# A change to a kernel

A Trainium2 kernel in raw Bass. Each change is traced through the code before it is run; then its result is given, and at the end why.

## The inputs

From the reference program:

~~~python
D_MODEL = 1024
BATCH = 1
SEQ = 512
DEPTH = 1
CHUNK = 64
SB_BLOCK = 128
SB_HEADS = 8
SB_HEAD_DIM = 64
SB_WIDTH = SB_HEADS * SB_HEAD_DIM
RET_HEADS = 8
RET_QK_DIM = 64
RET_V_DIM = 128
RET_QK_WIDTH = RET_HEADS * RET_QK_DIM
RET_V_WIDTH = RET_HEADS * RET_V_DIM
IN_COLS = 3 * SB_WIDTH + 2 * RET_QK_WIDTH + 2 * RET_V_WIDTH
N_BRANCHES = 2
ROPE_BASE = 10000.0
N_GROUPS = 4
EXPERTS_PER_GROUP = 4
N_EXPERTS = N_GROUPS * EXPERTS_PER_GROUP
TOP_K_IN_GROUP = 2
D_FF_EXPERT = 512
EPS = 1e-6
HEAD_DIM = 64
MIX_WIDTH = D_MODEL
N_HEADS_A = (MIX_WIDTH // 2) // HEAD_DIM
N_HEADS_B = (MIX_WIDTH // 2) // HEAD_DIM
D_NOPE = HEAD_DIM
D_ROPE = HEAD_DIM // 2
KV_RANK = 2 * HEAD_DIM
V_DIM = HEAD_DIM
IDX_HEADS = 8
IDX_DIM = HEAD_DIM
TOPK_MAX = 256
Q_BLOCK = 128
DILATED_PATTERNS = ((128, 1), (512, 4), (2048, 16))
CROSS_HEADS = 4
CROSS_HEAD_DIM = D_MODEL // CROSS_HEADS
MEM_TOKENS = 256
D_FF = 4 * D_MODEL
ROPE_THETA = 10000.0
NORM_EPS = 1e-6
_drawn_inputs = setup_inputs
def setup_inputs(seed=0):
    out = dict(first_inputs(seed))
    for name, value in second_inputs(seed + 1).items():
        if name != "x":
            out[name + "_2"] = value
    return out
def setup_inputs(seed=0):
    import zlib
    import numpy as np
    out = dict(_drawn_inputs(seed))
    spreads = {}
    factors = {'b_gate': 3.686,
     'ret_norm_g': 3.066,
     'b_group_router': 3.861,
     'b_expert_router': 4.508,
     'norm_mix_g_2': 3.004,
     'kv_norm_g_2': 8.0,
     'norm_cross_g_2': 8.0,
     'norm_mem_g_2': 8.0,
     'norm_mlp_g_2': 9.664,
     'norm_final_g_2': 7.425}
    for name, (base, spread) in spreads.items():
        noise = np.random.default_rng([zlib.crc32(name.encode()), seed]).standard_normal(out[name].shape)
        drawn = base * np.exp(spread * noise) if base else spread * noise
        out[name] = __import__('jax').numpy.asarray(drawn.astype(out[name].dtype))
    for name, factor in factors.items():
        out[name] = (out[name] * factor).astype(out[name].dtype)
    return out
~~~

## The kernel

This version passes the check below. Parts that the changes do not touch are left out, as marked.

~~~python
import numpy as np
import concourse.bass as bass
from concourse import mybir
F32 = mybir.dt.float32
FR = mybir.dt.float32r
I32 = mybir.dt.int32
U32 = mybir.dt.uint32
ACT = mybir.ActivationFunctionType
ALU = mybir.AluOpType
AX = mybir.AxisListType
P = 128
D = 1024
S = 512
KT = D // P
TB = S // P
HEADS = 8
# ... lines 17 to 21 left out
MEM = 256
# ... lines 23 to 41 left out
LAYERS = [("sb_q", 2), ("sb_k", 2), ("sb_v", 2), ("gate_sb", 4), ("sb_out", 2),
          ("ret_q", 2), ("ret_k", 2), ("ret_v", 4), ("ret_g", 4), ("gate_ret", 4), ("ret_out", 4), ("out", 4),
          ("q_idx", 2), ("k_idx", 1), ("ckv_wi", 1), ("q_nope", 2), ("q_rope", 2), ("k_rope", 1),
          ("q_b", 2), ("k_b", 2), ("v_b", 2), ("out2", 4), ("k_mem", 4), ("v_mem", 4), ("q_cross", 4),
# ... lines 46 to 57 left out
def build(nc, d, stop=None):
# ... lines 59 to 68 left out
    x_hi = at("x_hi", 48, [P, KT, S], FR)
    x_lo = at("x_lo", 64, [P, KT, S], FR)
# ... lines 71 to 77 left out
    before = at("before", 130, [P, P])
# ... lines 79 to 110 left out
        pool.tensor_tensor(w_lo[c % RING][:, :], raw[c % RING][:, :], w_hi[c % RING][:, :].bitcast(F32),
                           ALU.subtract).then_inc(lo_ready, 1)
    def loop(eng, n, body):
        if n == 1:
            body(0)
        else:
            with eng.Fori(0, n) as i:
                body(i)
    def turns(name):
        n = N_OF[name]
        return (n // 2, 2) if n % 2 == 0 else (1, 1)
    def per_chunk(name):
        return TILES_OF.get(name, 2 * N_OF[name]) // N_OF[name]
    def dense_sync(sp, name):
        n, k = turns(name)
        c0 = FIRST_CHUNK[name]
        loop(sp, n, lambda i: [load_chunk(sp, c0 + 4 + b, i) for b in range(k)])
    def dense_pool(pool, name, after=None):
        n, k = turns(name)
        c0 = FIRST_CHUNK[name]
        def body(i):
            for b in range(k):
                if after:
                    after(pool, i, b)
                split_lo(pool, c0 + 2 + b, i)
        loop(pool, n, body)
    def dense_act(act, name, evac=None):
        n, k = turns(name)
        c0, t0, per = FIRST_CHUNK[name], FIRST_TILE[name], per_chunk(name)
        def body(i):
            for b in range(k):
                for m in range(per if evac else 0):
                    j = per * b + m
                    act.wait_ge(tile_done, t0 + 1 + j + k * per * i)
                    act.wait_ge(consts_landed, N_CONSTS)
                    evac(act, i, j, (t0 + j) % 4)
                split_hi(act, c0 + 2 + b, t0 + per * (b + 1), i, k * per * i)
        loop(act, n, body)
    def dense_vector(dve, name, evac):
        n, k = turns(name)
        t0, per = FIRST_TILE[name], per_chunk(name)
        assert n == 1 or (k * per) % 4 == 0
        def body(i):
            for j in range(k * per):
                evac(dve, i, j, (t0 + j) % 4)
        loop(dve, n, body)
    def three_pass(pe, out, lh, ll, rh, rl, first, last):
# ... lines 158 to 164 stand in the diff
            pe.wait_ge(bank_free, t0 + 4)
        def body(i):
            for b in range(k):
                slot = (c0 + b) % RING
                wh = w_hi[slot][:, :].rearrange("p (m k n) -> p m k n", k=kts, n=P)
                wl = w_lo[slot][:, :].rearrange("p (m k n) -> p m k n", k=kts, n=P)
                pe.wait_ge(lo_ready, c0 + b + 1 + k * i)
                for m in range(per):
                    j = per * b + m
# ... lines 174 to 179 stand in the diff
                                            kt == 0, kt == kts - 1)
                        else:
                            mm = three_pass(pe, psum[:, bank, 0:n_tok], wh[:, m, kt, :], wl[:, m, kt, :],
                                            ah[:, kt, 0:n_tok], al[:, kt, 0:n_tok], kt == 0, kt == kts - 1)
                    mm.then_inc(tile_done, 1)
        if between:
            body(0)
            between()
            body(1)
        else:
            loop(pe, n, body)
    n_squared, n_added, n_summed, n_rooted, n_inverted, n_scaled, n_high, n_low = (
        sem("norm_" + x) for x in ("squared", "added", "summed", "rooted", "inverted", "scaled", "high", "low"))
    norms = {"all": 0, "split": 0}
    class Norm:
        def __init__(self, tag, x, gain, temps_kb, n_tok=S, hi=None, lo=None, out=None, bank=0):
            self.x, self.gain, self.n, self.hi, self.lo, self.out, self.bank = x, gain, n_tok, hi, lo, out, bank
            self.u, self.s = norms["all"], KT * norms["split"]
            norms["all"] += 1
            norms["split"] += hi is not None
            self.sq = [at(f"{tag}_sq{b}", temps_kb + 2 * b, [P, n_tok]) for b in range(2)]
            self.sum = at(f"{tag}_sum", temps_kb + 4, [P, n_tok])
            self.rms = at(f"{tag}_rms", temps_kb + 6, [P, n_tok])
            self.rstd = at(f"{tag}_rstd", temps_kb + 8, [P, n_tok])
            self.y = [at(f"{tag}_y{b}", temps_kb + 10 + 2 * b, [P, n_tok]) for b in range(3)] if hi is not None else None
        def wait_scaled(self, eng, n):
            eng.wait_ge(n_scaled, KT * self.u + n)
        def wait_split(self, eng, n=KT):
            eng.wait_ge(n_low, self.s + n)
        def act(self, act, arrived):
            sq0, add0 = KT * self.u, (KT - 1) * self.u
            for kt in range(KT):
                arrived(act, kt)
                if kt >= 2:
                    act.wait_ge(n_added, add0 + kt - 1)
                act.activation(self.sq[kt % 2][:, :], self.x[:, kt, :], ACT.Square).then_inc(n_squared, 1)
            act.wait_ge(n_summed, self.u + 1)
            act.activation(self.rms[:, :], psum[:, self.bank, 0:self.n], ACT.Sqrt, scale=1.0 / D, bias=col("eps"))\
               .then_inc(n_rooted, 1)
            if self.hi is not None:
                for kt in range(KT):
                    act.wait_ge(n_scaled, sq0 + kt + 1)
                    act.activation(self.hi[:, kt, :], self.y[kt % 3][:, :], ACT.Copy).then_inc(n_high, 1)
        def vector(self, dve, arrived):
            sq0, add0 = KT * self.u, (KT - 1) * self.u
            arrived(dve, KT - 1)
            for kt in range(1, KT):
# ... lines 227 to 236 left out
            def low(kt):
                dve.wait_ge(n_high, self.s + kt + 1)
                dve.tensor_tensor(self.lo[:, kt, :], self.y[kt % 3][:, :], self.hi[:, kt, :].bitcast(F32),
                                  ALU.subtract).then_inc(n_low, 1)
            for kt in range(KT):
# ... lines 242 to 246 left out
                if self.hi is not None and kt >= 1:
                    low(kt - 1)
            if self.hi is not None:
                low(KT - 1)
        def pe(self, pe):
            pe.wait_ge(n_added, (KT - 1) * (self.u + 1))
            pe.matmul(psum[:, self.bank, 0:self.n], ones[:, :], self.sum[:, :], start=True, stop=True)\
              .then_inc(n_summed, 1)
# ... lines 255 to 260 left out
    sb_q = at("sb_q", 144, [P, 4, S])
    sb_k = at("sb_k", 152, [P, 4, S])
    sb_v = at("sb_v", 160, [P, TB, S])
    x_landed = [sem(f"x_landed{g}") for g in range(4)]
    norm1 = Norm("norm1", res, "mix", 170, hi=x_hi, lo=x_lo)
    CONSTS = [("ident", ident), ("neg_tri", neg_tri), ("before", before), ("cos64", cos64), ("sin64", sin64),
              ("cos32", cos32), ("sin32", sin32), ("cols", cols)]
    N_CONSTS = 16 * len(CONSTS)
    fills = sem("fills")
    with nc.Block() as block:
        @block.sync
        def _(sp):
            for g in range(4):
                sp.dma_start(res[:, 2 * g:2 * g + 2, :], d["x"][:, 2 * g:2 * g + 2, :]).then_inc(x_landed[g], 16)
            for name, tile in CONSTS:
                sp.dma_start(tile[:, :], d[name]).then_inc(consts_landed, 16)
            for c in range(4):
                load_chunk(sp, c)
            for name in ("sb_q", "sb_k", "sb_v"):
                dense_sync(sp, name)
        @block.gpsimd
        def _(pool):
            pool.memset(ones[:, :], 1.0).then_inc(fills, 1)
            pool.memset(neg_ones[:, :], -1.0).then_inc(fills, 1)
            for c in range(RING):
                split_lo(pool, c)
            for name in ("sb_q", "sb_k", "sb_v"):
                dense_pool(pool, name)
        @block.vector
        def _(dve):
            dve.wait_ge(consts_landed, N_CONSTS)
            norm1.vector(dve, lambda e, kt: [e.wait_ge(x_landed[g], 16) for g in range(4)])
        @block.scalar
        def _(act):
            act.wait_ge(consts_landed, N_CONSTS)
            act.sem_inc(bank_free, 4)
            norm1.act(act, lambda e, kt: e.wait_ge(x_landed[kt // 2], 16))
            for c in range(RING):
                split_hi(act, c, 0)
            dense_act(act, "sb_q", lambda e, i, j, bank: e.activation(
                sb_q[:, j, :], psum[:, bank, :], ACT.Copy, scale=HD ** -0.5).then_inc(bank_free, 1))
            dense_act(act, "sb_k", lambda e, i, j, bank: e.activation(
                sb_k[:, j, :], psum[:, bank, :], ACT.Copy).then_inc(bank_free, 1))
            dense_act(act, "sb_v", lambda e, i, j, bank: e.activation(
                sb_v[:, j % 4, 256 * (j // 4):256 * (j // 4) + 256], psum[:, bank, 0:256], ACT.Copy)
                .then_inc(bank_free, 1))
        @block.tensor
# ... lines 308 to 315 stand in the diff
    zw = [at(f"sb_weight{b}", 178 + 5 * b, [P, SPAN]) for b in range(2)]
    Z = [flat[:, 1536 * b:1536 * b + SPAN] for b in range(2)]
    z_done, a_done, e_done, ln_done, l_done, lm_done, c_done, w_done, wm_done, y_done, y_high, y_low = (
        sem("sb_" + n) for n in ("scores", "abs", "exp", "ln", "softplus", "masked", "logs", "weights",
                                 "weights_masked", "values", "high", "low"))
    def span(j):
        n = S - P * j
        return SEG[n], n
    with nc.Block() as block:
        @block.tensor
        def _(pe):
            pe.wait_ge(bank_free, FIRST_TILE["gate_sb"] + 4)
            def scores(h):
                r = HD * (h % 2)
                if h >= 2:
                    pe.wait_ge(w_done, h - 1)
                for j in range(TB):
                    o, n = span(j)
                    mm = pe.matmul(Z[h % 2][:, o:o + n], sb_k[r:r + HD, h // 2, j * P:(j + 1) * P],
                                   sb_q[r:r + HD, h // 2, j * P:S], start=(j != 3), stop=True, skip_group_check=True)
                mm.then_inc(z_done, 1)
            def logs(h):
                pe.wait_ge(lm_done, h + 1)
                for j in range(TB):
                    o, n = span(j)
                    mm = pe.matmul(Z[h % 2][:, o:o + n], neg_tri[:, :], za[h % 2][:, o:o + n],
                                   start=False, stop=True, skip_group_check=True)
                    for j2 in range(j + 1, TB):
                        o2, n2 = span(j2)
                        mm = pe.matmul(Z[h % 2][:, o + n - n2:o + n], neg_ones[:, :], za[h % 2][:, o2:o2 + n2],
                                       start=False, stop=True, skip_group_check=True)
                mm.then_inc(c_done, 1)
            def values(h):
                r = HD * (h % 2)
                pe.wait_ge(wm_done, h + 1)
                if h >= 4:
                    pe.wait_ge(y_low, (h - 4) // 2 + 1)
                for j in range(TB):
                    o, n = span(j)
                    mm = pe.matmul(psum[r:r + HD, 6 + h // 2 % 2, S - n:S], sb_v[:, j, h * HD:(h + 1) * HD],
                                   zw[h % 2][:, o:o + n], start=(j == 0), stop=(j == TB - 1), skip_group_check=True)
                mm.then_inc(y_done, 1)
            scores(0)
            for h in range(HEADS):
                if h + 1 < HEADS:
                    scores(h + 1)
                logs(h)
# ... lines 363 to 366 left out
        def _(dve):
# ... lines 368 to 371 left out
            def low(p):
                dve.wait_ge(y_high, p + 1)
                dve.tensor_tensor(y_lo[:, p, :], psum[:, 6 + p % 2, :], y_hi[:, p, :].bitcast(F32), ALU.subtract)\
                   .then_inc(y_low, 1)
            for h in range(HEADS):
                softplus(h)
                if h >= 3 and h % 2 == 1:
                    low(h // 2 - 1)
            low(3)
        @block.scalar
        def _(act):
# ... lines 383 to 396 left out
            def high(p):
                act.wait_ge(y_done, 2 * p + 2)
                act.activation(y_hi[:, p, :], psum[:, 6 + p % 2, :], ACT.Copy).then_inc(y_high, 1)
            log1p(0)
            for h in range(HEADS):
# ... lines 402 to 404 left out
                if h >= 3 and h % 2 == 1:
                    high(h // 2 - 1)
            high(3)
# ... lines 408 to 454 left out
    with nc.Block() as block:
# ... lines 456 to 485 left out
        def _(pe):
            dense_pe(pe, "gate_sb", x_hi, x_lo)
            dense_pe(pe, "sb_out", y_hi, y_lo, kts=4)
            dense_pe(pe, "ret_q", x_hi, x_lo)
            dense_pe(pe, "ret_k", x_hi, x_lo)
            dense_pe(pe, "ret_v", x_hi, x_lo, token_major=True)
# ... lines 492 to 501 left out
    with nc.Block() as block:
# ... lines 503 to 543 left out
        def _(dve):
# ... lines 545 to 553 left out
            def norm(h):
# ... lines 555 to 559 left out
            for h in range(HEADS):
                decayed(h)
                if h >= 2:
                    norm(h - 2)
            norm(HEADS - 2)
            norm(HEADS - 1)
# ... lines 566 to 584 left out
    g_mul, g_hi, g_lo, m_add, m_hi, m_lo = (
        sem("mix_" + n) for n in ("gated", "gated_high", "gated_low", "sum", "high", "low"))
    norm2 = Norm("norm2", res, "ffn", 176, out=at("hn", 144, [P, KT, S]))
    hn = norm2.out
    with nc.Block() as block:
# ... lines 590 to 599 left out
        def _(act):
            t0, c0 = FIRST_TILE["ret_g"], FIRST_CHUNK["ret_g"]
            def high(t):
                act.wait_ge(g_mul, t + 1)
                act.activation(y_hi[:, t, :], g_tmp[t % 4][:, :], ACT.Copy).then_inc(g_hi, 1)
            for t in range(KT):
# ... lines 606 to 611 left out
                if t >= 1:
                    high(t - 1)
            high(KT - 1)
# ... lines 615 to 618 left out
            for t in range(KT):
                act.wait_ge(m_add, t + 1)
                act.activation(x_hi[:, t, :], mix[:, t, :], ACT.Copy).then_inc(m_hi, 1)
# ... lines 622 to 626 left out
        def _(dve):
# ... lines 628 to 640 left out
            def mix_low(t):
                dve.wait_ge(m_hi, t + 1)
                dve.tensor_tensor(x_lo[:, t, :], mix[:, t, :], x_hi[:, t, :].bitcast(F32), ALU.subtract).then_inc(m_lo, 1)
# ... lines 644 to 661 left out
        def _(pe):
            dense_pe(pe, "ret_g", x_hi, x_lo)
            dense_pe(pe, "gate_ret", x_hi, x_lo, drain=False)
            pe.wait_ge(g_lo, KT)
            dense_pe(pe, "ret_out", y_hi, y_lo)
            pe.wait_ge(m_lo, KT)
            dense_pe(pe, "out", x_hi, x_lo)
# ... lines 669 to 997 left out
    norm3 = Norm("norm3", res, "mix2", 154, hi=x_hi, lo=x_lo, bank=5)
# ... lines 999 to 1069 left out
    with nc.Block() as block:
# ... lines 1071 to 1189 left out
        def _(pe):
            dense_pe(pe, "q_idx", x_hi, x_lo)
            dense_pe(pe, "k_idx", x_hi, x_lo)
# ... lines 1193 to 1197 left out
            for kt in range(KT):
                mm = three_pass(pe, psum[:, t0 % 4, :], wh[:, 0, kt, :], wl[:, 0, kt, :], x_hi[:, kt, :], x_lo[:, kt, :],
                                kt == 0, kt == KT - 1)
            mm.then_inc(tile_done, 1)
            for q in range(TB):
                for kt in range(KT):
                    tok = slice(q * P, (q + 1) * P)
                    out = psum[:, (t0 + 1) % 4, q * HEADS:(q + 1) * HEADS]
                    pe.matmul(out, x_hi[:, kt, tok], wh[:, 1, kt, 0:HEADS], start=(q == 0 and kt == 0), stop=False,
                              skip_group_check=True)
                    pe.matmul(out, x_hi[:, kt, tok], wl[:, 1, kt, 0:HEADS], start=False, stop=False,
                              skip_group_check=True)
                    mm = pe.matmul(out, x_lo[:, kt, tok], wh[:, 1, kt, 0:HEADS], start=False, stop=(kt == KT - 1),
# ... lines 1211 to 1224 left out
            dense_pe(pe, "q_nope", x_hi, x_lo)
# ... lines 1226 to 1240 left out
            for name in ("q_rope", "k_rope", "q_b", "k_b"):
                dense_pe(pe, name, x_hi, x_lo)
            dense_pe(pe, "v_b", x_hi, x_lo, token_major=True)
    if stop == "proj":
        return dump(nc, d, sem, [(q_lat, 0, 8)])
    A_HEADS = 2 * HEADS
# ... lines 1247 to 1256 left out
    with nc.Block() as block:
# ... lines 1258 to 1262 left out
        def _(pe):
# ... lines 1264 to 1268 left out
                    o = SEG[n]
                    out, q = Z[h % 2][:, o:o + n], slice(qt * P, (qt + 1) * P)
                    if h < HEADS:
                        r = 32 * (h % 4)
                        parts = [(q_lat[:, h, q], c_kv[:, 0:n]), (q_r[r:r + 32, h // 4, q], k_r[r:r + 32, 0:n])]
                    else:
                        r, g = 32 * (h % 4), 2 * (h % HEADS // 4)
                        parts = [(q_b[r:r + 32, g + half, q], k_b[r:r + 32, g + half, 0:n]) for half in range(2)]
                    for k, (lhs, rhs) in enumerate(parts):
                        mm = pe.matmul(out, lhs, rhs, start=(k == 0 and qt != 0), stop=(k == 1), skip_group_check=True)
                mm.then_inc(s_done, 1)
            def transposes(h):
                pe.wait_ge(s_norm, h + 1)
                for j in range(TB):
                    o, n = span(j)
                    for qt in range(j, TB):
                        src = SEG[P * (qt + 1)] + P * j
                        dst = o + P * (qt - j)
                        mm = pe.transpose(Z[h % 2][:, dst:dst + P], score[h % 2][:, src:src + P], ident[:, :])
                mm.then_inc(t_done, 1)
            def values(h):
                r = HD * (h % 2)
                pe.wait_ge(t_read, h + 1)
                if h < HEADS:
                    if h >= 1:
                        pe.wait_ge(ol_read, h)
                    out = psum[:, 6, :]
                else:
                    out = psum[r:r + HD, 7, :]
                    if h % 2 == 0:
                        pe.wait_ge(av_low, h // 2)
                for j in range(TB):
                    o, n = span(j)
                    lhs = c_tok[:, j, :] if h < HEADS else v_b[:, j, (h % HEADS) * HD:(h % HEADS + 1) * HD]
                    mm = pe.matmul(out[:, S - n:S], lhs, prob_t[h % 2][:, o:o + n], start=(j == 0), stop=(j == TB - 1),
                                   skip_group_check=True)
                mm.then_inc(ol_done if h < HEADS else av_done, 1)
            def from_latents(h):
                r = HD * (h % 2)
                pe.wait_ge(ol_read, h + 1)
                if h % 2 == 0 and h >= 2:
                    pe.wait_ge(av_low, h // 2)
                pe.matmul(psum[r:r + HD, 7, :], w_uv[:, h, :], o_lat[h % 2][:, :], start=True, stop=True)\
                  .then_inc(av_done, 1)
            pe.wait_ge(bank_free, FIRST_TILE["out2"] + 4)
            pe.wait_ge(a_in, 32)
            scores(0)
# ... lines 1316 to 1327 stand in the diff
                dve.wait_ge(av_high, p + 1)
                dve.tensor_tensor(y_lo[:, p, :], psum[:, 7, :], y_hi[:, p, :].bitcast(F32), ALU.subtract)\
                   .then_inc(av_low, 1)
            def softmax(h):
                b = h % 2
                scale = (HD + 32) ** -0.5 if h < HEADS else HD ** -0.5
                dve.wait_ge(s_done, h + 1)
                if h >= 2:
                    dve.wait_ge(t_done, h - 1)
                if h == HEADS:
                    dve.wait_ge(a_in, 32)
                link(dve, dve.tensor_tensor(score[b][:, :], Z[b], (bias if h < HEADS else dil_bias)[:, :], ALU.add))
                for qt in range(TB):
                    n = P * (qt + 1)
                    ins = dve.tensor_reduce(smax[b][:, qt:qt + 1], score[b][:, SEG[n]:SEG[n] + n], AX.X, ALU.max)
                link(dve, ins)
                dve.tensor_scalar(snmax[b][:, :], smax[b][:, :], -scale, None, ALU.mult).then_inc(s_read, 1)
            def normalise(h):
                b = h % 2
                dve.wait_ge(s_exp, h + 1)
                link(dve, dve.reciprocal(sinv[b][:, :], ssum[b][:, :]))
                for qt in range(TB):
                    n = P * (qt + 1)
                    ins = dve.tensor_scalar(score[b][:, SEG[n]:SEG[n] + n], score[b][:, SEG[n]:SEG[n] + n],
                                            sinv[b][:, qt:qt + 1], None, ALU.mult)
# ... lines 1353 to 1363 stand in the diff
            def high(p):
                act.wait_ge(av_done, 2 * p + 2)
                act.activation(y_hi[:, p, :], psum[:, 7, :], ACT.Copy).then_inc(av_high, 1)
            def exp(h):
                b = h % 2
                scale = (HD + 32) ** -0.5 if h < HEADS else HD ** -0.5
                act.wait_ge(s_read, h + 1)
                for qt in range(TB):
                    n = P * (qt + 1)
                    ins = act.activation(score[b][:, SEG[n]:SEG[n] + n], score[b][:, SEG[n]:SEG[n] + n], ACT.Exp,
                                         bias=snmax[b][:, qt:qt + 1], scale=scale, accum_out=ssum[b][:, qt:qt + 1])
                ins.then_inc(s_exp, 1)
            def copy_t(h):
                act.wait_ge(t_done, h + 1)
                if h >= 2:
                    act.wait_ge(ol_done, min(h - 1, HEADS))
                if h - 2 >= HEADS:
                    act.wait_ge(av_done, h - 1)
                act.activation(prob_t[h % 2][:, :], Z[h % 2], ACT.Copy).then_inc(t_read, 1)
            def copy_latents(h):
                act.wait_ge(ol_done, h + 1)
                if h >= 2:
                    act.wait_ge(av_done, h - 1)
# ... lines 1387 to 1399 stand in the diff
    m_high = at("mem_hi", 144, [P, KT, MEM], FR)
    m_low = at("mem_lo", 152, [P, KT, MEM], FR)
    mem = at("mem", 176, [P, KT, MEM])
    norm_mem = Norm("norm_mem", mem, "mem", 184, n_tok=MEM, hi=m_high, lo=m_low, bank=5)
    norm_cross = Norm("norm_cross", res, "cross", 160, hi=x_hi, lo=x_lo, bank=4)
    norm_mlp = Norm("norm_mlp", res, "mlp", 160, hi=x_hi, lo=x_lo, bank=4)
    qc = at("q_cross", 160, [P, KT, S])
    kc = at("k_cross", 176, [P, KT, MEM])
    vc = at("v_cross", 184, [P, MEM // P, D])
    cs = [at(f"cross_score{b}", 144 + 4 * b, [P, TB, MEM]) for b in range(2)]
    ct = [at(f"cross_prob_t{b}", 152 + 4 * b, [P, MEM // P, S]) for b in range(2)]
    cmx, cnm, csm, cin = ([at(f"{n}{b}", 192 + (4 * i + b) / 32, [P, TB]) for b in range(2)]
                          for i, n in enumerate(("cmax", "cnmax", "csum", "cinv")))
    mem_landed, cs_done, cs_max, cs_exp, cs_norm, ct_done2, ct_read2, cv_done, cv_high, cv_low = (
        sem("cross_" + n) for n in ("mem", "scores", "max", "exp", "normed", "probs_t", "probs_t_read", "values",
                                    "values_high", "values_low"))
    def add_residual(dve, name):
        t0 = FIRST_TILE[name]
        for t in range(KT):
            dve.wait_ge(tile_done, t0 + t + 1)
            dve.tensor_tensor(res[:, t, :], res[:, t, :], psum[:, (t0 + t) % 4, :], ALU.add).then_inc(bank_free, 1)
    with nc.Block() as block:
        names = ("out2", "k_mem", "v_mem", "q_cross", "o_cross")
        @block.sync
        def _(sp):
            sp.dma_start(mem[:, :, :], d["mem"]).then_inc(mem_landed, 16)
            for name in names:
                dense_sync(sp, name)
        @block.gpsimd
        def _(pool):
            for name in names:
                dense_pool(pool, name)
        @block.scalar
        def _(act):
            norm_mem.act(act, lambda e, kt: e.wait_ge(mem_landed, 16))
            dense_act(act, "out2")
            norm_cross.act(act, lambda e, kt: e.wait_ge(bank_free, FIRST_TILE["out2"] + kt + 5))
            dense_act(act, "k_mem", lambda e, i, j, bank: e.activation(
                kc[:, bass.ds(4 * i + j, 1), :], psum[:, bank:bank + 1, 0:MEM], ACT.Copy).then_inc(bank_free, 1))
            dense_act(act, "v_mem", lambda e, i, j, bank: e.activation(
                vc[:, j % 2, bass.ds(512 * i + 256 * (j // 2), 256)], psum[:, bank, 0:256], ACT.Copy)
                .then_inc(bank_free, 1))
            dense_act(act, "q_cross", lambda e, i, j, bank: e.activation(
                qc[:, bass.ds(4 * i + j, 1), :], psum[:, bank:bank + 1, :], ACT.Copy).then_inc(bank_free, 1))
            def exp(h):
                act.wait_ge(cs_max, h + 1)
                for q in range(TB):
# ... lines 1447 to 1450 left out
            def copy_t(h):
                act.wait_ge(ct_done2, h + 1)
                if h >= 2:
                    act.wait_ge(cv_done, 2 * (h - 1))
                act.activation(ct[h % 2][:, :, :].rearrange("p m n -> p (m n)"), flat[:, 2048:3072], ACT.Copy)\
                   .then_inc(ct_read2, 1)
            def high(t):
                act.wait_ge(cv_done, t + 1)
                act.activation(y_hi[:, t, :], psum[:, 6 + t % 2, :], ACT.Copy).then_inc(cv_high, 1)
            exp(0)
            for h in range(CH_HEADS):
                if h + 1 < CH_HEADS:
                    exp(h + 1)
                copy_t(h)
                high(2 * h)
                high(2 * h + 1)
            dense_act(act, "o_cross")
            norm_mlp.act(act, lambda e, kt: e.wait_ge(bank_free, FIRST_TILE["o_cross"] + kt + 5))
        @block.vector
        def _(dve):
            norm_mem.vector(dve, lambda e, kt: None)
            add_residual(dve, "out2")
            dve.wait_ge(bank_free, FIRST_TILE["out2"] + KT + 4)
            norm_cross.vector(dve, lambda e, kt: None)
            def top(h):
                b = h % 2
                dve.wait_ge(cs_done, h + 1)
                link(dve, dve.tensor_reduce(cmx[b][:, :], flat[:, 1024 * b:1024 * b + 1024]
                                            .rearrange("p (q n) -> p q n", n=MEM), AX.X, ALU.max))
                dve.tensor_scalar(cnm[b][:, :], cmx[b][:, :], -CH_DIM ** -0.5, None, ALU.mult).then_inc(cs_max, 1)
            def normalise(h):
                b = h % 2
                dve.wait_ge(cs_exp, h + 1)
                link(dve, dve.reciprocal(cin[b][:, :], csm[b][:, :]))
                dve.tensor_tensor(cs[b][:, :, :], cs[b][:, :, :], wide(cin[b][:, :], [P, TB, MEM], 2), ALU.mult)\
                   .then_inc(cs_norm, 1)
            def low(t):
                dve.wait_ge(cv_high, t + 1)
                dve.tensor_tensor(y_lo[:, t, :], psum[:, 6 + t % 2, :], y_hi[:, t, :].bitcast(F32), ALU.subtract)\
                   .then_inc(cv_low, 1)
            top(0)
            for h in range(CH_HEADS):
                if h + 1 < CH_HEADS:
                    top(h + 1)
                normalise(h)
                if h >= 1:
                    low(2 * h - 2)
                    low(2 * h - 1)
            low(KT - 2)
            low(KT - 1)
            add_residual(dve, "o_cross")
            dve.wait_ge(bank_free, FIRST_TILE["o_cross"] + KT + 4)
            norm_mlp.vector(dve, lambda e, kt: None)
# ... lines 1504 to 1514 stand in the diff
                if h >= 2:
                    pe.wait_ge(cs_exp, h - 1)
                for q in range(TB):
                    for half in range(2):
                        mm = pe.matmul(flat[:, 1024 * b + 256 * q:1024 * b + 256 * (q + 1)],
                                       qc[:, 2 * h + half, q * P:(q + 1) * P], kc[:, 2 * h + half, :],
                                       start=(half == 0 and q % 2 == 0), stop=(half == 1), skip_group_check=True)
                mm.then_inc(cs_done, 1)
            def transposes(h):
                pe.wait_ge(cs_norm, h + 1)
                if h >= 1:
                    pe.wait_ge(ct_read2, h)
                for m in range(MEM // P):
                    for q in range(TB):
                        mm = pe.transpose(psum[:, 4 + m, q * P:(q + 1) * P], cs[h % 2][:, q, m * P:(m + 1) * P], ident[:, :])
                mm.then_inc(ct_done2, 1)
            def values(h):
                pe.wait_ge(ct_read2, h + 1)
                for half in range(2):
                    if h >= 1:
                        pe.wait_ge(cv_low, 2 * h - 1 + half)
                    for m in range(MEM // P):
                        o = CH_DIM * h + P * half
                        mm = pe.matmul(psum[:, 6 + half, :], vc[:, m, o:o + P], ct[h % 2][:, m, :], start=(m == 0),
                                       stop=(m == 1))
                    mm.then_inc(cv_done, 1)
            scores(0)
            for h in range(CH_HEADS):
                if h + 1 < CH_HEADS:
                    scores(h + 1)
                transposes(h)
                values(h)
            pe.wait_ge(cv_low, KT)
            dense_pe(pe, "o_cross", y_hi, y_lo)
            norm_mlp.pe(pe)
    if stop == "cross":
        return dump(nc, d, sem, [(res, 0, 8)])
    G = 4
    f_hi = [y_hi, at("f_hi", 144, [P, KT, S], FR)]
    f_lo = [y_lo, at("f_lo", 160, [P, KT, S], FR)]
    f_relu = [at(f"f_relu{b}", 176 + 2 * b, [P, S]) for b in range(4)]
    f_sq = [at(f"f_sq{b}", 196 + 2 * b, [P, S]) for b in range(2)]
    norm_end2 = Norm("norm_end2", res, "final", 184, out=res, bank=4)
    f_squared, f_high, f_low, stored = sem("mlp_squared"), sem("mlp_high"), sem("mlp_low"), sem("stored")
    ORDER = [n for n, _ in LAYERS[-2 * G:]]
    LAST = ORDER[-1]
    with nc.Block() as block:
# ... lines 1562 to 1570 left out
        def _(pool):
            for name in ORDER[:-1]:
                dense_pool(pool, name)
            for b in range(RING):
                split_lo(pool, FIRST_CHUNK[LAST] + 2 + b)
        @block.scalar
        def _(act):
            for name in ORDER:
                t0, c0, g = FIRST_TILE[name], FIRST_CHUNK[name], int(name[-1])
                if name[:2] == "up":
                    for t in range(KT):
                        act.wait_ge(tile_done, t0 + t + 1)
                        if KT * g + t >= 4:
                            act.wait_ge(f_squared, KT * g + t - 3)
                        act.activation(f_relu[t % 4][:, :], psum[:, (t0 + t) % 4, :], ACT.Relu).then_inc(bank_free, 1)
                        act.wait_ge(bank_free, t0 + t + 5)
                        act.activation(f_hi[g % 2][:, t, :], f_relu[t % 4][:, :], ACT.Square).then_inc(f_high, 1)
                        if t % 2 == 1:
                            split_hi(act, c0 + 2 + t // 2, t0 + t + 1)
                elif name != LAST:
                    dense_act(act, name)
                else:
                    for b in range(RING):
                        split_hi(act, c0 + 2 + b, t0 + 2 * (b + 1))
            norm_end2.act(act, lambda e, kt: e.wait_ge(bank_free, FIRST_TILE[LAST] + kt + 5))
        @block.vector
        def _(dve):
            def low(g, t):
                dve.wait_ge(f_high, KT * g + t + 1)
                dve.wait_ge(f_squared, KT * g + t + 1)
                dve.tensor_tensor(f_lo[g % 2][:, t, :], f_sq[t % 2][:, :], f_hi[g % 2][:, t, :].bitcast(F32),
                                  ALU.subtract).then_inc(f_low, 1)
            for name in ORDER:
                t0, g = FIRST_TILE[name], int(name[-1])
                if name[:2] == "up":
                    for t in range(KT):
                        dve.wait_ge(bank_free, t0 + t + 5)
                        if KT * g + t >= 2:
                            dve.wait_ge(f_low, KT * g + t - 1)
                        dve.tensor_tensor(f_sq[t % 2][:, :], f_relu[t % 4][:, :], f_relu[t % 4][:, :], ALU.mult)\
                           .then_inc(f_squared, 1)
                        if t >= 1:
                            low(g, t - 1)
                    low(g, KT - 1)
                else:
                    add_residual(dve, name)
            dve.wait_ge(bank_free, FIRST_TILE[LAST] + KT + 4)
# ... lines 1618 to 1624 stand in the diff
                    dense_pe(pe, name, x_hi, x_lo)
                else:
                    pe.wait_ge(f_low, KT * (g + 1))
                    dense_pe(pe, name, f_hi[g % 2], f_lo[g % 2])
            norm_end2.pe(pe)
def dump(nc, d, sem, what):
    s = sem("dumped")
    with nc.Block() as block:
        @block.sync
        def _(sp):
            for i, (t, o, n) in enumerate(what):
                ap = t[:, 0:n, :]
                sp.dma_start(d["out"][:, o:o + n, :], ap if t.dtype == F32 else ap.bitcast(F32)).then_inc(s, 16)
            sp.wait_ge(s, 16 * len(what))
def _chunks(w, kts=KT):
    k, n = w.shape
    per = CHUNK_COLS // (kts * P)
    w = w.reshape(kts, P, n // (per * P), per, P)
    return np.ascontiguousarray(w.transpose(2, 1, 3, 0, 4)).reshape(-1, P, CHUNK_COLS)
def _halves(width, heads, first):
    c = np.arange(width * heads).reshape(heads, 2, width // 2) + first * width
    return [c[:, 0].ravel(), c[:, 1].ravel()]
def _pad(w, n):
    return np.concatenate([w, np.zeros((w.shape[0], n - w.shape[1]), w.dtype)], axis=1)
def _cols(g):
    return np.asarray(g).reshape(-1, P).T
def _layout(v):
    a = {k: np.asarray(x) for k, x in v.items()}
    w_in, w_in2 = a["w_in"][0], a["w_in_2"][0]
    rope_half = [np.concatenate(_halves(HD, 4, 0)), np.concatenate(_halves(HD, 4, 4))]
    rh = np.concatenate(rope_half)
    o = np.cumsum([0, 512, 512, 512, 512, 512, 1024, 1024])
    wg, wd, wu = a["w_gate"][0], a["w_down_2"][0], a["w_up_2"][0]
    o2 = np.cumsum([0, 512, 256, 128, 32, 512, 64, 8, 512, 512, 512])
    r = np.arange(256).reshape(8, 32)
    swapped = np.concatenate([r[:, 16:], r[:, :16]], axis=1)
    qr = np.concatenate([r[:4].ravel(), swapped[:4].ravel(), r[4:].ravel(), swapped[4:].ravel()])
    kr = np.concatenate([np.tile(r[0], 4), np.tile(swapped[0], 4)])
    ki = np.concatenate([np.tile(np.arange(32), 4), np.tile(np.arange(32, 64), 4)])
    wkv = a["w_kv_cross_2"][0]
    parts = {
        "sb_q": w_in[:, o[0]:o[1]], "sb_k": w_in[:, o[1]:o[2]], "sb_v": w_in[:, o[2]:o[3]],
        "gate_sb": wg[:, :D], "sb_out": a["w_sb_out"][0],
        "ret_q": w_in[:, o[3] + rh], "ret_k": w_in[:, o[4] + rh], "ret_v": w_in[:, o[5]:o[6]],
        "ret_g": w_in[:, o[6]:o[7]], "gate_ret": wg[:, D:], "ret_out": a["w_ret_out"][0], "out": a["w_out"][0],
        "q_nope": w_in2[:, o2[0]:o2[1]], "q_rope": w_in2[:, o2[1] + qr], "k_rope": w_in2[:, o2[3] + kr],
        "ckv_wi": _pad(np.concatenate([w_in2[:, o2[2]:o2[3]], w_in2[:, o2[6]:o2[7]]], axis=1), 256),
        "q_idx": w_in2[:, o2[4] + rh], "k_idx": w_in2[:, o2[5] + ki],
        "q_b": w_in2[:, o2[7] + rh], "k_b": w_in2[:, o2[8] + rh], "v_b": w_in2[:, o2[9]:o2[10]],
        "out2": a["w_out_2"][0], "q_cross": a["w_q_cross_2"][0], "k_mem": wkv[:, :D], "v_mem": wkv[:, D:],
# ... lines 1675 to 1715 left out
    return {
        "x": np.ascontiguousarray(a["x"][0].T.reshape(KT, P, S).transpose(1, 0, 2)),
        "mem": np.ascontiguousarray(a["mem_2"][0].T.reshape(KT, P, MEM).transpose(1, 0, 2)),
# ... lines 1719 to 1747 left out
~~~

## The check

Each version is built for the chip and then run in the instruction-level simulator with its race detector on. The run must end, and the outputs must be finite and agree with the reference within bounds. A version can fail by a data race, a semaphore race, a deadlock, NaN or inf, wrong values, a read of memory that it has not written, or a refusal by the build. The simulator fills memory that was never written with NaN and refuses most reads of bytes that still belong to an earlier tile.

## Change 1, to the kernel above

~~~diff
--- before.py
+++ after.py
@@ -158,7 +158,8 @@
         pe.matmul(out, lh, rh, start=first, stop=False)
         pe.matmul(out, lh, rl, start=False, stop=False)
         return pe.matmul(out, ll, rh, start=False, stop=last)
-    def dense_pe(pe, name, ah, al, n_tok=S, kts=KT, token_major=False, drain=True, between=None):
+    def dense_pe(pe, name, ah, al, n_tok=S, kts=KT, token_major=False, drain=True, between=None,
+                 norm=None):
         n, k = turns(name)
         c0, t0, per = FIRST_CHUNK[name], FIRST_TILE[name], per_chunk(name)
         if drain and t0:
@@ -174,6 +175,8 @@
                     bank = (t0 + j) % 4
                     pe.wait_ge(bank_free, t0 + j + 1 + k * per * i)
                     for kt in range(kts):
+                        if norm and j == 0:
+                            norm.wait_split(pe, kt + 1)
                         if token_major:
                             mm = three_pass(pe, psum[:, bank, 0:2 * P], ah[:, kt, m * P:(m + 1) * P],
                                             al[:, kt, m * P:(m + 1) * P], wh[:, :, kt, :], wl[:, :, kt, :],
@@ -308,8 +311,7 @@
         def _(pe):
             pe.wait_ge(fills, 2)
             norm1.pe(pe)
-            norm1.wait_split(pe)
-            dense_pe(pe, "sb_q", x_hi, x_lo, drain=False)
+            dense_pe(pe, "sb_q", x_hi, x_lo, drain=False, norm=norm1)
             dense_pe(pe, "sb_k", x_hi, x_lo, drain=False)
             dense_pe(pe, "sb_v", x_hi, x_lo, token_major=True, drain=False)
     za = [at(f"sb_log{b}", 168 + 5 * b, [P, SPAN]) for b in range(2)]
@@ -1316,12 +1318,12 @@
             for h in range(A_HEADS + 1):
                 if h + 1 < A_HEADS:
                     scores(h + 1)
+                if h < A_HEADS:
+                    transposes(h)
                 if h >= 1:
                     values(h - 1)
-                if h < A_HEADS:
-                    transposes(h)
-                if 1 <= h <= HEADS:
-                    from_latents(h - 1)
+                if 2 <= h <= HEADS + 1:
+                    from_latents(h - 2)
         @block.vector
         def _(dve):
             def low(p):
@@ -1353,11 +1355,13 @@
                 ins.then_inc(s_norm, 1)
             softmax(0)
             for h in range(A_HEADS):
-                if h >= 3 and h % 2 == 1:
+                if h >= HEADS + 3 and h % 2 == 1:
                     low(h // 2 - 1)
                 normalise(h)
                 if h + 1 < A_HEADS:
                     softmax(h + 1)
+                if 3 <= h < HEADS + 3 and h % 2 == 1:
+                    low(h // 2 - 1)
             low(A_HEADS // 2 - 1)
         @block.scalar
         def _(act):
@@ -1387,13 +1391,15 @@
                 act.activation(o_lat[h % 2][:, :], psum[:, 6, :], ACT.Copy).then_inc(ol_read, 1)
             exp(0)
             for h in range(A_HEADS):
-                if h >= 3 and h % 2 == 1:
+                if h >= HEADS + 3 and h % 2 == 1:
                     high(h // 2 - 1)
+                copy_t(h)
                 if 1 <= h <= HEADS:
                     copy_latents(h - 1)
-                copy_t(h)
                 if h + 1 < A_HEADS:
                     exp(h + 1)
+                if 3 <= h < HEADS + 3 and h % 2 == 1:
+                    high(h // 2 - 1)
             high(A_HEADS // 2 - 1)
     if stop == "att":
         return dump(nc, d, sem, [(y_hi, 0, 8)])
@@ -1504,11 +1510,9 @@
         @block.tensor
         def _(pe):
             dense_pe(pe, "out2", y_hi, y_lo, between=lambda: norm_mem.pe(pe))
-            norm_mem.wait_split(pe)
-            dense_pe(pe, "k_mem", m_high, m_low, n_tok=MEM, between=lambda: norm_cross.pe(pe))
+            dense_pe(pe, "k_mem", m_high, m_low, n_tok=MEM, norm=norm_mem, between=lambda: norm_cross.pe(pe))
             dense_pe(pe, "v_mem", m_high, m_low, token_major=True)
-            norm_cross.wait_split(pe)
-            dense_pe(pe, "q_cross", x_hi, x_lo)
+            dense_pe(pe, "q_cross", x_hi, x_lo, norm=norm_cross)
             pe.wait_ge(bank_free, FIRST_TILE["o_cross"] + 4)
             def scores(h):
                 b = h % 2
@@ -1618,7 +1622,6 @@
             norm_end2.vector(dve, lambda e, kt: None)
         @block.tensor
         def _(pe):
-            norm_mlp.wait_split(pe)
             for name in ORDER:
                 g = int(name[-1])
                 if name[:2] == "up":
~~~

### Trace

1. The diff, in order.
   - `dense_pe` gains `norm=None`. On tile `j == 0` it calls `norm.wait_split(pe, kt + 1)` before each `kt` (semaphore `n_low`).
   - Block 1: `norm1.wait_split(pe)` gives way to `norm=norm1` on sb_q (x_hi, x_lo, banks 0 to 3).
   - Attention PE: `transposes(h)` moves before `values(h - 1)`, and `from_latents` lags by two heads, `2 <= h <= HEADS + 1`. This touches banks 6 and 7, `ol_read`, `av_done` and `av_low`.
   - Attention DVE: `low` for 3 <= h < 11 moves to the end of the trip.
   - Attention ACT: `copy_t` moves before `copy_latents`, and `high` for 3 <= h < 11 moves to the end of the trip.
   - Cross block: `norm=norm_mem` on k_mem and `norm=norm_cross` on q_cross replace the two full waits.
   - MLP block: `norm_mlp.wait_split(pe)` is removed.

2. sb_q with `norm1`. Can a matmul read a tile before it is split? At tile 0, kt = 0 the wait is `n_low >= self.s + 1`, and at kt = 7 it is `self.s + 8`. `low(kt)` waits for `n_high` at kt + 1 before it increments `n_low`, so both x_hi[kt] and x_lo[kt] are written when the wait is met. Tile 0 passes all eight, so later tiles need none. Norm1's sum is in bank 0, which is also tile 0's bank. ACT's Sqrt reads it before `n_rooted`, which precedes scaling on the DVE, hence before the first `n_low`. No conflict arises.

3. k_mem and q_cross. In a hardware loop the wait value is constant, and a later trip meets it at once because `n_low` only rises. `kc` at 176 lies on `mem`, `vc` at 184 on norm_mem's temporaries, and `qc` at 160 on norm_cross's temporaries. Could an evacuation overwrite them too early? Evacuating tile 0 waits on `tile_done`, and that tile needs all eight splits. The reuse is ordered as before.

4. The attention PE order, first trips.
   - Trip 0: scores(1), transposes(0).
   - Trip 1: scores(2), transposes(1), values(0).
   - Trip 2: scores(3), transposes(2), values(1), from_latents(0).
   
   values(1) waits `ol_read >= 1`, from copy_latents(0) on ACT trip 1, which follows copy_t(1). copy_t(1) waits `t_done >= 2`, and transposes(1) is issued before values(0). copy_latents(0) then waits `ol_done >= 1`, which values(0) gives. These trips run. The opening lines of `scores` are left out; they are taken to run as in the passing version.

5. A middle trip: does the extra lag block a reuse of bank 7? from_latents(2) is at trip 4 and waits `av_low >= 1`. low(0) is at the end of DVE trip 3 and needs high(0), at the end of ACT trip 3. That waits `av_done >= 2`, so it needs from_latents(1), which PE issues in trip 3. It closes. Likewise from_latents(6) at trip 8 waits `av_low >= 3`. low(2) and high(2), at trip 7, wait `av_done >= 6`, given by from_latents(5) in trip 7. It closes.
   `o_lat` also holds: copy_latents(h-1) on ACT trip h waits `av_done >= h - 2`, from from_latents(h-3) on PE trip h-1.

6. The crossover from latent heads to plain heads. HEADS = 8 and A_HEADS = 16. Trip 8 ends with `values(7)` and `from_latents(6)`. The increments of `av_done` so far are from_latents(0) to (6), seven in all. Trip 9 issues scores(10), transposes(9), then `values(8)`, and only after that `from_latents(7)`, since `2 <= 9 <= 9`.
   In `values(8)` the branch for h >= HEADS takes `out = psum[r:r + HD, 7, :]`, and because 8 is even, `pe.wait_ge(av_low, h // 2)` waits for `av_low >= 4`.

7. Can `av_low` reach 4 with seven completions? `av_low` rises once per `low(p)`, so 4 needs low(3). `low(3)` begins with `dve.wait_ge(av_high, p + 1)`, that is 4, so it needs high(3). `high(3)` begins with `act.wait_ge(av_done, 2 * p + 2)`, that is 8. The printed increments of `av_done` are those at the end of `from_latents` and of `values` for h >= HEADS. The eighth would come from from_latents(7), behind values(8) on the PE queue, or from values(8) itself, which is the instruction held back. In the old order from_latents(7) ended trip 8, before values(8).
   The cycle is: values(8) waits for low(3), low(3) for high(3), high(3) for from_latents(7), and from_latents(7) stands behind values(8). The Trainium skill's architecture page gives each engine its own instruction stream, synchronised by semaphores; PE cannot pass its blocked wait to run a later matmul.

8. Do ACT and DVE reach those points without some other route? ACT trip 9 runs copy_t(9), whose transposes(9) were issued ahead of values(8). Its `ol_done` wait is min(8, 8) = 8, met by values(7), and `h - 2 >= HEADS` is false for 9. The condition `1 <= h <= HEADS` skips copy_latents. exp(10) needs softmax(10), whose scores(10) were also issued. Then ACT stops in high(3), and DVE stops in low(3) at the end of its trip 9. No engine can move, whatever the timing.

9. The removed `norm_mlp.wait_split(pe)`. The up0 projection's `bank_free` drain covers only o_cross's residual adds, which precede norm_mlp's vector work. Only the boundary between the two Blocks would then order the x_hi and x_lo writes before those reads, and no printed line states what the boundary waits for. This remains a possible fault, but the MLP lies after attention, so it is not reached.

10. Weighing. The split waits of steps 2 and 3 are sound, and the middle trips of attention run. The fault of steps 6 and 7 is certain on every schedule and comes before the doubtful removal of step 9. The forecast is that the run hangs in attention at head 8: PE held on `av_low >= 4`, DVE on `av_high >= 4`, ACT on `av_done >= 8`.

Verdict before the run: it deadlocks (chance of passing: 2 in 100).

### Result

The version deadlocked.

~~~text
DeadlockException: Deadlock detected!
simulate(): machine quiescent with 47 timeline(s) still parked — deadlock:
  core 0 I-6778: parked on SemWait { wait: SyncWait { sync_type: semaphore, id: 234, ant_name: Some("att_values_low"), wait_mode: sem_ge_imm, wait_value: Some(4), wait_reg: None }, receive_overhead_ns: 29 }
  core 0 I-7121: parked on SemWait { wait: SyncWait { sync_type: semaphore, id: 233, ant_name: Some("att_values_high"), wait_mode: sem_ge_imm, wait_value: Some(4), wait_reg: None }, receive_overhead_ns: 7 }
[cut]
~~~

## Trying a fix

Step 7 found this fault. I-6778 parks on att_values_low (`av_low`) at 4, the wait of `values(8)`; I-7121 parks on att_values_high (`av_high`) at 4, the wait of `low(3)`. The rest is cut. `from_latents(7)` must be issued ahead of `values(8)`.

~~~diff
--- before.py
+++ after.py
@@ -1321,8 +1321,8 @@
                 if h < A_HEADS:
                     transposes(h)
+                if 2 <= h <= HEADS + 1:
+                    from_latents(h - 2)
                 if h >= 1:
                     values(h - 1)
-                if 2 <= h <= HEADS + 1:
-                    from_latents(h - 2)
         @block.vector
         def _(dve):
~~~

In trip 9 `from_latents(7)` needs only `ol_read >= 8`, given after `values(7)`, and makes `av_done` 8, so `high(3)` and `low(3)` release `values(8)`. Middle trips still close: `from_latents(2)` finds `low(0)` fed by trip 3. Through `high`, the later `low` calls need only `av_done` counts issued ahead of the `av_low` waits that they release. The new order could expose a hidden race. The removed `norm_mlp` wait is a smaller risk, since `out2` already reads `y_lo` across a Block boundary with no printed wait on `av_low`. Chance of passing: 90 in 100.

The patched version passed the check.

The pass confirms that attention no longer stops at head 8; the patched version was not run on a chip. The patch cures the fault and keeps the two-head lag. It gives up `values(h - 1)` going first: on even trips from 4 to 8 it now stands behind the `av_low` wait of `from_latents(h - 2)`. Reading `att_values_low` as `av_low` and `att_values_high` as `av_high` rests on left-out lines and is likely. No other printed place needs this mend.

## Why change 1 failed

The rule that decides the case is the code's queue order and semaphore counts: a wait cannot be met if the increment it needs, directly or through waits on other engines, is queued behind it on the same engine. Before the change, `from_latents(7)` ended trip 8, ahead of `values(8)`.

The Trainium skill's page on debugging hangs names unsatisfiable semaphore waits as a cause of hangs, so a chip would likely hang too; not run.

The trace in hindsight. Steps 6 and 7 decided it, and both hold. Step 8's ACT and DVE positions recount correctly.

Step 4 rested on the left-out opening of `scores`; the run got as far as head 8, which supports that assumption. Step 9's doubt, the removed `norm_mlp.wait_split(pe)`, is not settled by the deadlock, which comes earlier. The patched version leaves that line out as well, and its pass raises no objection to it in the simulator; this settles nothing about a chip.

To carry over. When a change delays a producer on an in-order queue, count the semaphore increments issued before each later wait on that queue, especially at the trip where the loop switches from one kind of head to another.
